# A change to a kernel

A Trainium2 kernel in raw Bass. Each change is traced through the code before it is run; then its result is given, and at the end why.

## The inputs

From the reference program:

~~~python
D_MODEL = 1024
BATCH = 1
SEQ = 256
DEPTH = 2
GRID_W = 64
CTX_LEN = 256
HEAD_DIM = 64
BLK = 128
WINDOW = 128
ROPE_THETA = 10000.0
EPS = 1e-6
NEG = -1e30
N_HEADS_A = 8
N_KV_A = 2
GROUP_A = N_HEADS_A // N_KV_A
N_HEADS_B = 8
N_KV_B = 2
GROUP_B = N_HEADS_B // N_KV_B
QA_W = N_HEADS_A * HEAD_DIM
KVA_W = N_KV_A * HEAD_DIM
QB_W = N_HEADS_B * HEAD_DIM
KVB_W = N_KV_B * HEAD_DIM
IN_AB = QA_W + 2 * KVA_W + QB_W + 2 * KVB_W
AB_SPLITS = (QA_W, QA_W + KVA_W, QA_W + 2 * KVA_W, QA_W + 2 * KVA_W + QB_W, QA_W + 2 * KVA_W + QB_W + KVB_W)
MIX_AB = QA_W + QB_W
N_HEADS_C = 8
DV_C = 2 * HEAD_DIM
IN_C = 3 * N_HEADS_C * DV_C
MIX_C = N_HEADS_C * DV_C
N_GROUPS = 4
EXPERTS_PER_GROUP = 8
N_EXPERTS = N_GROUPS * EXPERTS_PER_GROUP
TOP_K = 2
D_EXPERT = 512
N_EVEN = (DEPTH + 1) // 2
N_ODD = DEPTH // 2
NSA_HEADS = 8
NSA_KV_GROUPS = 2
NSA_HEAD_DIM = 64
NSA_BRANCHES = 3
CMP_BLOCK = 32
CMP_STRIDE = 16
CMP_HIDDEN = 256
SEL_BLOCK = 64
N_SELECT = 16
N_LOCAL = 2
MLA_HEADS = 8
def setup_inputs(seed=0):
    out = dict(first_inputs(seed))
    for name, value in second_inputs(seed + 1).items():
        if name != "x":
            out[name + "_2"] = value
    return out
def setup_inputs(seed=0):
    import zlib
    import numpy as np
    out = dict(_drawn_inputs(seed))
    spreads = {}
    factors = {'norm_mix': 3.235,
     'qn_a': 8.0,
     'kn_a': 8.0,
     'sink_a': 8.0,
     'qn_b': 8.0,
     'kn_b': 8.0,
     'qn_c': 6.568,
     'kn_c': 6.87,
     'lam_c': 2.722,
     'b_group': 5.61,
     'b_expert': 8.0,
     'cmp_pos_k_2': 7.8,
     'mla_q_norm_2': 8.0,
     'mla_kv_norm_2': 3.194,
     'nsa_out_norm_2': 4.353,
     'mla_out_norm_2': 4.192,
     'mlp_norm_2': 2.843}
    for name, (base, spread) in spreads.items():
        noise = np.random.default_rng([zlib.crc32(name.encode()), seed]).standard_normal(out[name].shape)
        drawn = base * np.exp(spread * noise) if base else spread * noise
        out[name] = __import__('jax').numpy.asarray(drawn.astype(out[name].dtype))
    for name, factor in factors.items():
        out[name] = (out[name] * factor).astype(out[name].dtype)
    return out
~~~

## The kernel

This version passes the check below. Parts that the changes do not touch are left out, as marked.

~~~python
from contextlib import ExitStack, contextmanager
import numpy as np
import concourse.bass as bass
from concourse import mybir
P = 128
D = 1024
KB = D // P
DEPTH = 2
SEQ = 256
CTX = 256
TOK = SEQ + CTX
HD = 64
NEG = -1e30
EPS = 1e-6
GROUPS, PER_GROUP, EXPERTS = 4, 8, 32
# ... lines 16 to 20 left out
SCALE = HD ** -0.5
MLA_D = 96
# ... lines 23 to 41 left out
    at, out = 0, {}
    for name, width in spec:
# ... lines 44 to 48 left out
    part = np.arange(P)
# ... lines 50 to 53 left out
    half = HD // 2
    inv = (np.float32(10000.0) ** (-np.arange(0, half, 2, dtype=np.float32) / half)).astype(np.float32)
    rows, cols = np.repeat(np.arange(4, dtype=np.float32), 64), np.tile(np.arange(64, dtype=np.float32), 4)
# ... lines 57 to 78 left out
    def __init__(self, sem, unit=1):
        self.sem, self.unit, self.n, self.laps = sem, unit, 0, []
    def value(self, back=0):
        value = (self.n - back) * self.unit
        if not self.laps:
            return max(value, 0)
        for i, per in self.laps:
            if per:
                value = value + i * (per * self.unit)
        return value
    def next(self, more=1):
        self.n += more
        return self.value()
# ... lines 92 to 103 left out
def build(nc, t):
    f32, i32 = mybir.dt.float32, mybir.dt.int32
    ALU, ACT, AX = mybir.AluOpType, mybir.ActivationFunctionType, mybir.AxisListType.X
# ... lines 107 to 109 left out
    with ctx:
        def sb(name, shape, dt=f32):
            return ctx.enter_context(nc.sbuf_tensor(name, shape, dt))
        def sem(name):
            return ctx.enter_context(nc.semaphore(name))
        par, con = sb("par", [P, par_w]), sb("con", [P, con_w])
        ring = sb("ring", [P, RING, CHUNK])
        X = sb("X", [P, 4, D])
        hT = sb("hT", [P, KB, TOK])
        gate = sb("gate", [P, 2, 2, D])
        rows = sb("rows", [P, 4, D])
        arena = sb("arena", [P, 18432])
        psum = ctx.enter_context(nc.psum_tensor("psum", [P, 8, 512], f32))
        def pa(name, at=0, width=None):
            o, w = par_at[name]
            return par[:, o + at:o + at + (width or w - at)]
        def co(name, at=0, width=None):
            o, w = con_at[name]
            return con[:, o + at:o + at + (width or w - at)]
# ... lines 129 to 133 left out
        gain8 = sb("gain8", [P, 6, HD])
        nsink = sb("nsink", [P, 8])
        lam = sb("lam", [P, 8])
# ... lines 137 to 139 left out
        scaler = sb("scaler", [P, 4, P])
        mhalf = sb("mhalf", [P, 8])
# ... lines 142 to 153 stand in the diff
        SQ, TX, TA, TB = rows[:, 1, 0:512], rows[:, 1, 512:1024], rows[:, 2, 0:512], rows[:, 2, 512:1024]
        KDUP = [rows[:, 3, 0:256], rows[:, 3, 256:512]]
        TMP = rows[:, 3, 512:1024]
        hrow = arena[:, 0:4096].rearrange("p (t n) -> p t n", t=4)
        facc = arena[:, 4096:8192].rearrange("p (t n) -> p t n", t=4)
        xgT = arena[:, 8192:10240].rearrange("p (b k n) -> p b k n", b=2, k=KB)
        pick = arena[:, 10240:11264].rearrange("p (b t n) -> p b t n", b=2, t=4)
        share = arena[:, 11264:12288].rearrange("p (b t n) -> p b t n", b=2, t=4)
# ... lines 162 to 168 left out
        PR = arena[:, 0:2 * IN2].rearrange("p (t n) -> p t n", t=2)
# ... lines 170 to 183 left out
        VM = spare[:, 2048:3072].rearrange("p (t n) -> p t n", t=2)
# ... lines 185 to 195 left out
        zeroed = sem("zeroed")
        loaded = [sem(f"loaded{i}") for i in range(RING)]
        used = sem("used")
        mm_v, v_free = sem("mm_v"), sem("v_free")
        mm_a, a_free = sem("mm_a"), sem("a_free")
        v_step, a_step, p_step = sem("v_step"), sem("a_step"), sem("p_step")
        c_ready, mod_row = sem("c_ready"), sem("mod_row")
        x_tile = sem("x_tile")
        x_ready, ss_ready, rs_done, xn_ready, gain_ready = (sem(n) for n in ("x_ready", "ss_ready", "rs_done", "xn_ready", "gain_ready"))
# ... lines 205 to 210 stand in the diff
        mod_loaded, mod_free, mod_product, mod_taken = (sem(n) for n in ("mod_loaded", "mod_free", "mod_product", "mod_taken"))
        diag_ready = sem("diag_ready")
        rounds_ready = sem("rounds_ready")
        late = [{n: sem(f"late_{n}{l}") for n in ("loaded", "free", "product", "v", "a", "step", "round", "added")} for l in range(2)]
        def row(src, off, n):
            return src[off:off + n]
        def cols512(w, c):
# ... lines 218 to 251 stand in the diff
                nk = P * (m + 1)
                q = [qT2[:, h // 2, P * m:P * m + P] for h in range(8)]
                out.append(dict(nk=16, heads=list(range(8)), mask=(0, co("cmp_add", at=16 * m, width=16)), sink=None, dv=HD, scale=SCALE,
                                scores=[(q[h], kC[:, h // 4, h % 2, :]) for h in range(8)], pv_all=vBD,
                                gate=(m, 0), keep=co("cmp_keep", at=16 * m, width=1), out=oA[:, m, 0:512], first=True))
                for kind in ("sel", "win", "mla"):
                    w = 0 if kind == "sel" else 1
                    for h0 in range(0, 8, 1024 // nk):
                        hs = list(range(h0, h0 + 1024 // nk))[:8]
                        g = dict(nk=nk, heads=hs, mask=(P * m, co("causal")), sink=None, dv=HD)
                        if kind == "mla":
                            g.update(scale=MLA_SCALE, out=oA[:, m, 512 + HD * h0:512 + HD * (hs[-1] + 1)],
                                     scores=[(qM[0:MLA_D, h, P * m:P * m + P], kM[0:MLA_D, h, 0:nk]) for h in hs],
                                     pv=[[VM[:, b, HD * h:HD * h + HD] for b in range(m + 1)] for h in hs])
                        else:
                            v0 = VW2 if w else VS2
                            g.update(scale=SCALE, out=oA[:, m, HD * h0:HD * (hs[-1] + 1)], gate=(m, 1 + w), first=False,
                                     scores=[(q[h], kSW[:, w, h // 4, h % 2, 0:nk]) for h in hs],
                                     pv=[[PR[:, b, v0 + HD * (h // 4):v0 + HD * (h // 4) + HD] for b in range(m + 1)] for h in hs])
                        out.append(g)
            return out
        AB = [dict(norm=[(0, 8, 0)], v=None, q=(0, 4, 0), k=None),
              dict(norm=[(0, 2, 1), (4, 4, 2)], v=(128, 128, 0), q=(256, 2, 4), k=(0, 0)),
              dict(norm=[(0, 4, 2), (4, 2, 3)], v=(384, 128, 128), q=(0, 2, 6), k=(256, 2))]
        def width(g):
            return g["nk"] * len(g["heads"])
        def flat(bank):
            return psum[:, bank:bank + 2, :].rearrange("p a n -> p (a n)")
        block = ctx.enter_context(nc.Block())
        @block.gpsimd
# ... lines 282 to 288 stand in the diff
            def rsqrt(out, total, n):
                pool.tensor_scalar(out, total, EPS * n, None, ALU.add).then_inc(p_step, 1)
# ... lines 291 to 295 left out
            def rsqrt_heads(jobs, n, width=8):
# ... lines 297 to 300 left out
            def pads2():
# ... lines 302 to 304 left out
                pool.memset(hv, 0.0).then_inc(zeroed, 1)
            def latents():
                for m in range(2):
                    rsqrt_heads(1, 256, 1)
                    rsqrt_heads(1, P, 1)
# ... lines 310 to 321 stand in the diff
                rsqrt_rows(2)
                if not l:
# ... lines 324 to 329 left out
        def _(act):
# ... lines 331 to 335 left out
            turned = Tally(att_t)
            job = [0]
            own = {}
            def so_far(sem):
                return own.setdefault(sem.name, Tally(sem)).next()
# ... lines 341 to 368 left out
            def norm(n, which, tiles):
                act.wait_ge(gain_ready, n + 1)
                for k in range(1, KB, 2):
                    act.wait_ge(mm_a, jobs.next())
                    bank = next_bank()
                    for a, b, r in [(0, 256, 1), (256, 512, 0)] if len(tiles) == 4 else [(0, 256, 0)]:
                        inst = act.activation(hT[:, k, a:b], bank[:, a:b], ACT.Identity,
                                              bias=modT[:, 24 * which + k, r:r + 1], scale=gain[:, which, k, r:r + 1])
                    inst.then_inc(a_free, 1)
                    act.wait_ge(a_free, so_far(a_free))
            def turned2(g):
                for k in range(1, KB, 2):
                    act.wait_ge(mm_a, jobs.next())
                    bank = next_bank()
                    act.activation(hT[:, k, 0:SEQ], bank[:, 0:SEQ], ACT.Copy, scale=g2[:, g + k:g + k + 1]).then_inc(a_free, 1)
                    act.wait_ge(a_free, so_far(a_free))
            def norm2(n, g):
# ... lines 386 to 392 stand in the diff
                    act.activation(kSW[64:128, which, :, 1, cols], k[64:128], ACT.Copy).then_inc(a_free, 1)
                    act.wait_ge(a_free, so_far(a_free))
                for c in range(4):
                    for m in range(2):
                        cols = slice(P * m, P * m + P)
                        act.wait_ge(mm_a, jobs.next())
                        bank = next_bank()
                        if c == 0:
                            act.activation(qT2[:, :, cols], bank.rearrange("p (h n) -> p h n", h=4), ACT.Copy).then_inc(a_free, 1)
# ... lines 402 to 445 left out
            def heads_ab():
                for j in range(12):
                    cols = slice(P * (j % 4), P * (j % 4) + P)
                    b = AB[j // 4]
                    act.wait_ge(mm_a, jobs.next())
                    bank = next_bank()
                    _, nq, q0 = b["q"]
# ... lines 453 to 462 stand in the diff
                for c in range(4):
                    for tile in range(4) if c >= 2 else (2, 3):
                        act.wait_ge(mm_a, jobs.next())
# ... lines 466 to 474 stand in the diff
                            act.wait_ge(a_free, so_far(a_free))
            def attention(groups):
                def exps(g):
                    act.wait_ge(att_m, exps_in.next())
                    b, nk, heads = (exps_in.n - 1) % 4, g["nk"], len(g["heads"])
                    s = psum[:, 2 * (b % 2):2 * (b % 2) + 2, :].rearrange("p a n -> p (a n)")
                    if g["sink"] is not None:
                        act.activation(esink[:, b, 0:heads], mx[:, b, 0:heads], ACT.Exp)
                    for u in range(heads):
                        inst = act.activation(probs[:, b % 2, nk * u:nk * u + nk], s[:, nk * u:nk * u + nk], ACT.Exp,
                                              bias=nbias[:, b, u:u + 1], scale=g["scale"], accum_out=psums[:, b, u:u + 1])
                    inst.then_inc(att_e, 1)
                    act.wait_ge(att_e, so_far(att_e))
                exps(groups[0])
                for n in range(len(groups)):
                    act.wait_ge(att_t, turned.next())
                    if width(groups[n]) == 1024:
                        act.activation(probsT[:, (turned.n - 1) % 2, 512:1024], psum[:, 5, :], ACT.Copy).then_inc(att_ta, 1)
                        act.wait_ge(att_ta, so_far(att_ta))
                    else:
                        act.activation(mark[:, 1:2], par[:, 0:1], ACT.Copy).then_inc(att_ta, 1)
# ... lines 496 to 501 stand in the diff
                act.wait_ge(exp_ready, so_far(exp_ready))
            def outputs_T(nt, gains=None):
                for k in range(1, KB, 2):
                    act.wait_ge(mm_a, jobs.next())
                    bank = next_bank()
                    scale = 1.0 if gains is None else gains[:, 0:1]
                    act.activation(hT[:, k, 0:P * nt], bank[:, 0:P * nt], ACT.Copy, scale=scale).then_inc(a_free, 1)
                    act.wait_ge(a_free, so_far(a_free))
            def moe(l):
# ... lines 511 to 514 left out
                for tile in range(nt):
                    inst = act.activation(route[:, 1, tile, 0:4], route[:, 0, tile, 0:4], ACT.Exp,
                                          bias=route[:, 2, tile, 0:1], accum_out=route[:, 2, tile, 1:2])
# ... lines 518 to 551 left out
                with laps(act, nt, {product: 5 * EXPERTS, mine: 3 * EXPERTS}) as r:
                    with act.If(count > r):
                        with laps(act, EXPERTS, {product: 5, mine: 3}):
# ... lines 555 to 558 left out
                            act.activation(siluG, psum[:, 4, :], ACT.Silu).then_inc(s["a"], 1)
                            act.wait_ge(s["a"], so_far(s["a"]))
                            act.wait_ge(s["product"], product.next(2))
                            act.activation(ySlot[:, 0:512], psum[:, 7, :], ACT.Copy).then_inc(s["a"], 1)
                            act.wait_ge(s["a"], so_far(s["a"]))
                            product.n += 1
                    act.end_ifs()
            start()
# ... lines 567 to 575 stand in the diff
            squares([0, 1, 2, 3])
            chunks.n += 8
            norm(2, 0, [0, 1, 2, 3])
            act.wait_ge(x_ready, 2)
# ... lines 580 to 586 stand in the diff
            for l in range(DEPTH):
                norm2(4 + 2 * l, G_ATTN + KB * l)
# ... lines 589 to 591 left out
                attention(groups_2())
# ... lines 593 to 599 left out
        def _(dve):
            jobs, chunks = Tally(mm_v), Tally(used)
            heads_done, norms_done = Tally(hs_done), Tally(rs_done)
            scored, expd, turned, valued = Tally(att_s), Tally(att_e), Tally(att_t), Tally(att_pv)
# ... lines 604 to 606 left out
            def so_far(sem):
                return own.setdefault(sem.name, Tally(sem)).next()
            def next_bank():
                job[0] += 1
                return psum[:, (job[0] - 1) % 4, :]
            def gains2():
                for name, at, n in (("attn_norm", G_ATTN, D), ("q_norm", G_Q, 256), ("kv_norm", G_KV, P),
                                    ("mix_norm", G_MIX, 512), ("mlp_norm", G_MLP, D)):
                    w = par_at[name][1]
                    inst = dve.tensor_scalar(g2[:, at:at + w], pa(name), n ** 0.5, None, ALU.mult)
                inst.then_inc(v_step, 1)
                dve.wait_ge(v_step, so_far(v_step))
# ... lines 619 to 625 stand in the diff
            def mod_gains(l, w):
                g = pa(("norm_mix", "norm_ffn")[w], at=KB * l, width=KB)[:, :, None].to_broadcast([P, KB, 2])
                dve.tensor_scalar(scale1[:, w, :, :], modT[:, 8 + 24 * w:16 + 24 * w, :], 1.0, D ** 0.5, ALU.add, ALU.mult).then_inc(v_step, 1)
# ... lines 629 to 639 left out
            def with_bias(l, c, bank):
                bias = pa("b_mod", at=6 * KB * l, width=6 * KB)[:, bass.ds(4 * c, 4), None].to_broadcast([P, 4, 2])
# ... lines 642 to 766 left out
            def attention(groups):
# ... lines 768 to 780 left out
                        dve.tensor_scalar(nbias[:, b, 0:heads], mx[:, b, 0:heads], -g["scale"], None, ALU.mult).then_inc(att_m, 1)
# ... lines 782 to 784 left out
                        dve.scalar_tensor_tensor(nbias[:, b, 0:heads], mx[:, b, 0:heads], -g["scale"], nsink[:, h:h + heads], ALU.mult, ALU.min).then_inc(v_step, 1)
# ... lines 786 to 788 left out
                def evac(g):
                    dve.wait_ge(att_t, turned.next())
                    w = min(512, width(g))
                    dve.tensor_copy(probsT[:, (turned.n - 1) % 2, 0:w], psum[:, 4, 0:w]).then_inc(att_tv, 1)
                    dve.wait_ge(att_tv, so_far(att_tv))
                def output(g):
                    dve.wait_ge(att_pv, valued.next())
                    dve.wait_ge(att_e, expd.next())
                    b, heads, dv = (valued.n - 1) % 4, len(g["heads"]), g["dv"]
                    den = psums[:, b, 0:heads]
# ... lines 799 to 801 left out
                    dve.reciprocal(rden[:, b, 0:heads], den).then_inc(v_step, 1)
                    dve.wait_ge(v_step, so_far(v_step))
                    o = psum[:, 6 + b % 2, 0:heads * dv].rearrange("p (u n) -> p u n", u=heads)
                    r = rden[:, b, 0:heads]
# ... lines 806 to 808 left out
                    if "gate" in g:
                        m, branch = g["gate"]
# ... lines 811 to 824 stand in the diff
                        dve.tensor_tensor(g["out"], g["out"], rows[:, 3, 0:heads * dv], ALU.add).then_inc(att_o, 1)
                        dve.wait_ge(att_o, so_far(att_o))
                    else:
                        dve.tensor_tensor(g["out"].rearrange("p (u n) -> p u n", u=heads), o,
                                     rden[:, b, 0:heads, None].to_broadcast([P, heads, dv]), ALU.mult).then_inc(att_o, 1)
                        dve.wait_ge(att_o, so_far(att_o))
                maxima(groups[0])
                for n in range(len(groups)):
                    if n + 1 < len(groups):
                        maxima(groups[n + 1])
                    evac(groups[n])
# ... lines 836 to 842 stand in the diff
                dve.tensor_tensor(LP[:, 0:128].rearrange("p (a n) -> p a n", a=2), lp[:, 0:4:2, :], lp[:, 1:4:2, :], ALU.mult).then_inc(v_step, 1)
                dve.wait_ge(v_step, so_far(v_step))
                dve.tensor_reduce(lam[:, 0:2], LP[:, 0:128].rearrange("p (a n) -> p a n", a=2), AX, ALU.add).then_inc(routed, 1)
                dve.wait_ge(routed, so_far(routed))
                dve.wait_ge(exp_ready, exp_in.next())
                dve.tensor_tensor(lam[:, 4:5], lam[:, 2:3], lam[:, 3:4], ALU.subtract).then_inc(v_step, 1)
                dve.wait_ge(v_step, so_far(v_step))
                dve.tensor_scalar(lam[:, 6:7], lam[:, 4:5], LAM_INIT, None, ALU.add).then_inc(v_step, 1)
                dve.wait_ge(v_step, so_far(v_step))
            def rms_rows(heads, scratch):
                o = [oA[:, tile, :].rearrange("p (h n) -> p h n", h=heads) for tile in range(2)]
                at = [1 + (heads_done.n + tile) % 2 for tile in range(2)]
# ... lines 855 to 865 left out
            def outputs_T(nt, gains=None):
                for k in range(0, KB, 2):
                    dve.wait_ge(mm_v, jobs.next())
                    bank = next_bank()
                    if gains is None:
                        inst = dve.tensor_copy(hT[:, k, 0:P * nt], bank[:, 0:P * nt])
                    else:
                        inst = dve.tensor_scalar(hT[:, k, 0:P * nt], bank[:, 0:P * nt], gains[:, 0:1], None, ALU.mult)
                    inst.then_inc(v_free, 1)
                    dve.wait_ge(v_free, so_far(v_free))
# ... lines 876 to 1258 left out
            def final_norm():
                dve.wait_ge(rs_done, norms_done.next())
                dve.wait_ge(final_in, 16)
                for m in range(2):
                    dve.tensor_scalar(rows[:, m, :], X[:, 2 + m, :], rstd[:, 0, m:m + 1], D ** 0.5, ALU.mult, ALU.mult).then_inc(v_step, 1)
                    dve.wait_ge(v_step, so_far(v_step))
                    dve.tensor_tensor(rows[:, m, :], rows[:, m, :], arena[:, 0:D], ALU.mult).then_inc(x_ready, 1)
# ... lines 1266 to 1271 left out
                mod_rows(c)
                mod_columns(0, c)
# ... lines 1274 to 1290 stand in the diff
            moe(1)
            for l in range(DEPTH):
# ... lines 1293 to 1296 left out
                attention(groups_2())
# ... lines 1298 to 1305 left out
        def _(pe):
            v_done, a_done = Tally(v_free), Tally(a_free)
            vi, ai, chunk = [0], [0], [0]
            chunk_in = [Tally(s, 16) for s in loaded]
            xn, rws, outs, picks = Tally(xn_ready), Tally(rows_ready), Tally(att_o), Tally(pick_ready)
            expd, tv, ta = Tally(att_e), Tally(att_tv), Tally(att_ta)
            mixed, choice = Tally(mod_row), Tally(chosen)
            def v_bank():
                v_done.n += 1
                vi[0] += 1
                return psum[:, (vi[0] - 1) % 4, :]
            def a_bank():
                a_done.n += 1
                ai[0] += 1
                return psum[:, 4 + (ai[0] - 1) % 4, :]
# ... lines 1321 to 1330 left out
            def transpose(out, in_):
                return pe.transpose(out, in_, ident)
# ... lines 1333 to 1432 left out
            def attention(groups):
                pe.wait_ge(v_free, v_done.value())
                pe.wait_ge(a_free, a_done.value())
                base = att_n[0]
                att_n[0] += len(groups)
                def scores(n):
                    g = groups[n]
                    if base + n >= 2:
                        pe.wait_ge(att_e, base + n - 1)
                    s = psum[:, 2 * ((base + n) % 2):2 * ((base + n) % 2) + 2, :].rearrange("p a n -> p (a n)")
                    for u, (q, k) in enumerate(g["scores"]):
                        inst = pe.matmul(s[:, g["nk"] * u:g["nk"] * u + g["nk"]], q, k, start=True, stop=True)
                    inst.then_inc(att_s, 1)
                def turn(n):
                    pe.wait_ge(att_e, base + n + 1)
                    if base + n:
                        pe.wait_ge(att_tv, base + n)
                        pe.wait_ge(att_ta, base + n)
                    p = probs[:, (base + n) % 2, :]
                    for b in range(width(groups[n]) // P):
                        inst = transpose(psum[:, 4 + b // 4, P * (b % 4):P * (b % 4) + P], p[:, P * b:P * b + P])
                    inst.then_inc(att_t, 1)
                def values(n):
                    g = groups[n]
                    pe.wait_ge(att_tv, base + n + 1)
                    pe.wait_ge(att_ta, base + n + 1)
                    if base + n >= 2:
                        pe.wait_ge(att_o, base + n - 1)
                    pT, dv, b = probsT[:, (base + n) % 2, :], g["dv"], 0
                    o = psum[:, 6 + (base + n) % 2, :]
                    if "pv_all" in g:
                        inst = pe.matmul(o, pT[:, 0:P], g["pv_all"].rearrange("p h n -> p (h n)"), start=True, stop=True)
                    for u, vs in enumerate(g.get("pv", [])):
                        for m, vb in enumerate(vs):
                            inst = pe.matmul(o[:, dv * u:dv * u + dv], pT[:, P * b:P * b + P], vb, start=m == 0, stop=m == len(vs) - 1)
                            b += 1
                    inst.then_inc(att_pv, 1)
                scores(0)
                for n in range(len(groups)):
                    if n + 1 < len(groups):
                        scores(n + 1)
                    if n:
                        values(n - 1)
# ... lines 1476 to 1495 stand in the diff
                for c in range(2):
                    w = k512(weights(2))
# ... lines 1498 to 1669 left out
            def turn(parts):
                pe.wait_ge(rows_ready, rws.next())
                for part in parts:
                    pe.wait_ge(a_free, a_done.value(back=3))
                    bank = a_bank()
                    for j, x in enumerate(part):
                        inst = transpose(bank[0:x.shape[-1], P * j:P * j + P], x)
                    inst.then_inc(mm_a, 1)
# ... lines 1678 to 1762 left out
            def mlp():
# ... lines 1764 to 1785 left out
                for c in range(16):
                    w = weights(1)[0].rearrange("p (k n) -> p k n", k=2)
                    for f in range(2):
                        for m in range(2):
                            for h in range(2):
# ... lines 1791 to 1794 left out
                                elif f and c == 15:
                                    inst.then_inc(mm_v, 1)
# ... lines 1797 to 1799 left out
            for c in (0, 2):
                mod_products(c)
# ... lines 1802 to 1808 stand in the diff
            moe(0)
            for c in range(PAIRS // 2, MOD_BLOCKS, 2):
                mod_products(c)
                mod_folds(c)
# ... lines 1813 to 1819 stand in the diff
                norm(2)
                project2()
                compress()
                attention(groups_2())
# ... lines 1824 to 1936 left out
    heads = np.concatenate([g[n][0] for n in ("qn_a", "kn_a", "qn_b", "kn_b", "qn_c", "kn_c")])
# ... lines 1938 to 1970 left out
~~~

## The check

Each version is built for the chip and then run in the instruction-level simulator with its race detector on. The run must end, and the outputs must be finite and agree with the reference within bounds. A version can fail by a data race, a semaphore race, a deadlock, NaN or inf, wrong values, a read of memory that it has not written, or a refusal by the build. The simulator fills memory that was never written with NaN and refuses most reads of bytes that still belong to an earlier tile. The race detector takes semaphore waits and drains, with what follows from them, as order. Queue order serves between TensorE's matmuls and transposes, except in the row-tile case below; on another engine it does not order a compute instruction's write after an earlier compute instruction's read, whatever the distance. It also counts as data races, when nothing orders them, two engines on one PSUM bank and 32-partition quadrant, reads included; two matmuls from different row tiles of one tiling mode into one bank and quadrant; and two Pool instructions in which different Q7 cores both read or both write the same 16 partitions, the cores being counted from each operand's start partition. A wait on an engine's compute instruction covers its earlier compute instructions. Most reads of SBUF or PSUM bytes last written under another tensor's name are refused, padding included.

## Change 1, to the kernel above

~~~diff
--- before.py
+++ after.py
@@ -142,12 +142,14 @@
         nbias, psums, esink, rden, mx = (sb(n, [P, 4, 8]) for n in ("nbias", "psums", "esink", "rden", "mx"))
         mrow = arena[:, 9216:10240].rearrange("p (b n) -> p b n", b=2)
         qT = arena[:, 0:4096].rearrange("p (h n) -> p h n", h=8)
-        kP = arena[:, 4096:8192].rearrange("p (g s n) -> p g s n", g=4, s=2)
+        kD = arena[:, 4096:6144].rearrange("p (g n) -> p g n", g=4)
         vA = arena[:, 8192:9216].rearrange("p (t n) -> p t n", t=4)
         probs = arena[:, 12288:14336].rearrange("p (b n) -> p b n", b=2)
         probsT = arena[:, 14336:16384].rearrange("p (b n) -> p b n", b=2)
+        probs_ab = [arena[:, o:o + 1024] for o in (12288, 13312, 6144, 7168)]
+        probs_c = [arena[:, o:o + 1024] for o in (12288, 13312, 2048, 3072)]
         oA = rows
-        qP = arena[:, 0:4096].rearrange("p (h s n) -> p h s n", h=8, s=2)
+        qC = arena[:, 0:2048].rearrange("p (h n) -> p h n", h=8)
         kT = arena[:, 4096:8192].rearrange("p (h n) -> p h n", h=8)
         vC = arena[:, 8192:12288].rearrange("p (t n) -> p t n", t=4)
         R = [rows[:, 0, 0:512], rows[:, 0, 512:1024]]
@@ -205,6 +207,10 @@
         hs_ready, hs_done, rows_ready = sem("hs_ready"), sem("hs_done"), sem("rows_ready")
         att_s, att_m, att_e, att_t, att_tv, att_ta, att_pv, att_o = (
             sem(n) for n in ("att_s", "att_m", "att_e", "att_t", "att_tv", "att_ta", "att_pv", "att_o"))
+        ab_scored, ab_biased, ab_exp, ab_rden, ab_scaled, ab_turned, ab_tv, ab_ta, ab_pv, ab_out = (
+            sem("ab_" + n) for n in ("scored", "biased", "exp", "rden", "scaled", "turned", "tv", "ta", "pv", "out"))
+        c_scored, c_biased, c_exp, c_rden, c_scaled, c_mixed, c_turned, c_ta, c_pv, c_out = (
+            sem("c_" + n) for n in ("scored", "biased", "exp", "rden", "scaled", "mixed", "turned", "ta", "pv", "out"))
         routed, exp_ready, chosen, pick_ready, sil_ready = (
             sem(n) for n in ("routed", "exp_ready", "chosen", "pick_ready", "sil_ready"))
         final_in, c_in = sem("final_in"), sem("c_in")
@@ -218,34 +224,23 @@
             return [w[512 * h:512 * h + 512, 512 * c:512 * c + 512].rearrange("(k p) n -> p k n", p=P) for h in range(2)]
         def rows256(w, c):
             return w[256 * c:256 * c + 256, :].rearrange("(k p) n -> p k n", p=P)
-        def groups_ab():
+        def steps_ab():
             out = []
-            for tile in (2, 3):
-                for p in range(8):
-                    out.append(dict(tile=tile, nk=512, heads=[2 * p, 2 * p + 1]))
-            for tile in (0, 1):
-                for p in range(4):
-                    out.append(dict(tile=tile, nk=256, heads=list(range(4 * p, 4 * p + 4))))
+            for tile in (2, 3, 0, 1):
+                nk = 512 if tile >= 2 else 256
+                wide = 512 // nk
+                for kind in range(2):
+                    for j in range(4 // wide):
+                        out.append(dict(tile=tile, nk=nk, wide=wide, kind=kind, pair=j * wide, kv=2 * kind + j * wide // 2,
+                                        first=j == 0, last=j == 4 // wide - 1, unit=len(out), head=2 * j * wide))
+            unit = -1
             for g in out:
-                tile, nk = g["tile"], g["nk"]
-                g["scores"] = [(qT[:, h // 2, P * tile:P * tile + P], kP[:, h // 4, h % 2, 0:nk]) for h in g["heads"]]
-                local = tile >= 2 and g["heads"][0] < 8
-                g["mask"] = (256, co("window", 256 * (tile - 2), 256)) if local else None
-                g["sink"] = g["heads"][0] if g["heads"][0] < 8 else None
-                g["pv"] = [[vA[:, b, HD * (h // 4):HD * (h // 4) + HD] for b in range(nk // P)] for h in g["heads"]]
-                g["dv"], g["out"] = HD, oA[:, tile, HD * g["heads"][0]:HD * (g["heads"][-1] + 1)]
-                g["scale"] = SCALE
+                unit += g["first"]
+                g["unit"] = unit
             return out
-        def groups_c():
-            out = []
-            for tile in (0, 1):
-                for h in range(8):
-                    out.append(dict(
-                        nk=512, heads=[h, h], mask=None, sink=None, dv=P, scale=SCALE, diff=True,
-                        scores=[(qP[:, h, s, P * tile:P * tile + P], kT[:, h, :]) for s in range(2)],
-                        pv=[[vC[:, b, P * h:P * h + P] for b in range(4)]] * 2,
-                        out=oA[:, tile, P * h:P * h + P]))
-            return out
+        AB_STEPS = steps_ab()
+        AB_WIDE = sum(g["nk"] == 512 for g in AB_STEPS)
+        C_STEPS = [(tile, h) for tile in range(2) for h in range(8)]
         def groups_2():
             out = []
             for m in (0, 1):
@@ -282,7 +277,6 @@
         def _(pool):
             pool.dma_start(con[:, :], t["consts"]).then_inc(consts_in, 16)
             pool.memset(cpad[:, :, :], 0.0).then_inc(zeroed, 1)
-            pool.memset(kP, 0.0).then_inc(zeroed, 1)
             pool.memset(mhalf[:, :], -0.5).then_inc(p_step, 1)
             ss, hs, step = Tally(ss_ready), Tally(hs_ready), Tally(p_step)
             step.n = 1
@@ -310,12 +304,26 @@
             def pads():
                 pool.wait_ge(x_ready, 2)
                 rsqrt_rows(4)
-                pool.memset(qP, 0.0).then_inc(zeroed, 1)
+            def scale_ab():
+                for n, g in enumerate(AB_STEPS):
+                    pool.wait_ge(ab_rden, n + 1)
+                    nk = g["nk"]
+                    for u in range(2 * g["wide"]):
+                        p = probs_ab[n % 4][:, nk * u:nk * u + nk]
+                        inst = pool.tensor_scalar(p, p, rden[:, n % 4, u:u + 1], None, ALU.mult)
+                    inst.then_inc(ab_scaled, 1)
+            def scale_c():
+                for n in range(len(C_STEPS)):
+                    pool.wait_ge(c_rden, n + 1)
+                    p = probs_c[n % 4][:, 512:1024]
+                    pool.tensor_scalar(p, p, rden[:, n % 4, 1:2], None, ALU.mult).then_inc(c_scaled, 1)
             rsqrt_rows(4)
             rsqrt_heads(12, HD)
+            scale_ab()
             rsqrt_rows(4)
             pads()
             rsqrt_heads(2 * 2 + 2 * 4, HD)
+            scale_c()
             rsqrt_heads(2, P)
             rsqrt_rows(2)
             for l in range(DEPTH):
@@ -386,7 +394,7 @@
                 squares([2, 3])
                 turned2(g)
             def project2(l):
-                act.wait_ge(zeroed, 4)
+                act.wait_ge(zeroed, 2)
                 def halves(bank, which, cols):
                     k = bank[:, 0:256].rearrange("p (g n) -> p g n", g=2)
                     act.activation(kSW[0:64, which, :, 0, cols], k[0:64], ACT.Copy)
@@ -453,10 +461,7 @@
                     inst = act.activation(qT[:, q0:q0 + nq, cols], bank[:, 0:P * nq].rearrange("p (h n) -> p h n", h=nq), ACT.Copy)
                     if b["k"]:
                         g0 = b["k"][1]
-                        ks = bank[:, 256:512].rearrange("p (g n) -> p g n", g=2)
-                        act.wait_ge(zeroed, 2)
-                        act.activation(kP[0:64, g0:g0 + 2, 0, cols], ks[0:64], ACT.Copy)
-                        inst = act.activation(kP[64:128, g0:g0 + 2, 1, cols], ks[64:128], ACT.Copy)
+                        inst = act.activation(kD[:, g0:g0 + 2, cols], bank[:, 256:512].rearrange("p (g n) -> p g n", g=2), ACT.Copy)
                     inst.then_inc(a_free, 1)
                     act.wait_ge(a_free, so_far(a_free))
             def heads_c():
@@ -466,9 +471,7 @@
                         bank = next_bank().rearrange("p (h n) -> p h n", h=4)
                         if c < 2:
                             cols = slice(P * (tile - 2), P * (tile - 2) + P)
-                            act.wait_ge(zeroed, 3)
-                            act.activation(qP[0:64, 4 * c:4 * c + 4, 0, cols], bank[0:64], ACT.Copy)
-                            act.activation(qP[64:128, 4 * c:4 * c + 4, 1, cols], bank[64:128], ACT.Copy).then_inc(a_free, 1)
+                            act.activation(qC[:, 4 * c:4 * c + 4, cols], bank, ACT.Copy).then_inc(a_free, 1)
                             act.wait_ge(a_free, so_far(a_free))
                         else:
                             act.activation(kT[:, 4 * c - 8:4 * c - 4, P * tile:P * tile + P], bank, ACT.Copy).then_inc(a_free, 1)
@@ -496,6 +499,51 @@
                         act.wait_ge(att_ta, so_far(att_ta))
                     if n + 1 < len(groups):
                         exps(groups[n + 1])
+            def attention_ab():
+                def exps(n):
+                    g, b = AB_STEPS[n], n % 4
+                    act.wait_ge(ab_biased, n + 1)
+                    nk, heads = g["nk"], 2 * g["wide"]
+                    s = flat(2 * (n % 2))
+                    if not g["kind"]:
+                        act.activation(esink[:, b, 0:heads], mx[:, b, 0:heads], ACT.Exp)
+                    for u in range(heads):
+                        inst = act.activation(probs_ab[b][:, nk * u:nk * u + nk], s[:, nk * u:nk * u + nk], ACT.Exp,
+                                              bias=nbias[:, b, u:u + 1], accum_out=psums[:, b, u:u + 1])
+                    inst.then_inc(ab_exp, 1)
+                def evac(n):
+                    if AB_STEPS[n]["nk"] == 512:
+                        act.wait_ge(ab_turned, n + 1)
+                        act.activation(probsT[:, n % 2, 512:1024], psum[:, 5, :], ACT.Copy).then_inc(ab_ta, 1)
+                def finish(g):
+                    act.wait_ge(ab_pv, g["unit"] + 1)
+                    cols = slice(P * g["tile"], P * g["tile"] + P)
+                    act.activation(hT[:, 4 * g["kind"]:4 * g["kind"] + 4, cols],
+                                   psum[:, 6 + g["unit"] % 2, :].rearrange("p (k n) -> p k n", k=4), ACT.Copy).then_inc(ab_out, 1)
+                exps(0)
+                exps(1)
+                for n in range(len(AB_STEPS)):
+                    evac(n)
+                    if n + 2 < len(AB_STEPS):
+                        exps(n + 2)
+                    if n >= 2 and AB_STEPS[n - 2]["last"]:
+                        finish(AB_STEPS[n - 2])
+                finish(AB_STEPS[-1])
+            def attention_c():
+                def exps(n):
+                    b = n % 4
+                    act.wait_ge(c_biased, n + 1)
+                    for u in range(2):
+                        inst = act.activation(probs_c[b][:, 512 * u:512 * u + 512], psum[:, 2 * (n % 2) + u, :], ACT.Exp,
+                                              bias=nbias[:, b, u:u + 1], accum_out=psums[:, b, u:u + 1])
+                    inst.then_inc(c_exp, 1)
+                exps(0)
+                exps(1)
+                for n in range(len(C_STEPS)):
+                    act.wait_ge(c_turned, n + 1)
+                    act.activation(probsT[:, n % 2, 0:512], psum[:, 4 + n % 2, :], ACT.Copy).then_inc(c_ta, 1)
+                    if n + 2 < len(C_STEPS):
+                        exps(n + 2)
             def lam_exp():
                 act.wait_ge(routed, routing.next())
                 act.activation(lam[:, 2:4], lam[:, 0:2], ACT.Exp).then_inc(exp_ready, 1)
@@ -567,9 +615,8 @@
             lam_exp()
             norm(0, 0, [0, 1, 2, 3])
             heads_ab()
-            attention(groups_ab())
+            attention_ab()
             chunks.n += 24 + 6
-            outputs_T(4)
             gates(0)
             chunks.n += 4
             moe(0)
@@ -580,7 +627,7 @@
             gates(1)
             heads_c()
             chunks.n += 12
-            attention(groups_c())
+            attention_c()
             outputs_T(2, sub8)
             chunks.n += 4
             moe(1)
@@ -619,7 +666,9 @@
             def init():
                 dve.wait_ge(params_in, 16)
                 dve.wait_ge(consts_in, 16)
-                dve.tensor_scalar(gain8[:, :, :], pa("head_gain").rearrange("p (a n) -> p a n", a=6), HD ** 0.5, None, ALU.mult)
+                gains = pa("head_gain").rearrange("p (a n) -> p a n", a=6)
+                dve.tensor_scalar(gain8[:, 0:6:2, :], gains[:, 0:6:2, :], HD ** 0.5 * SCALE, None, ALU.mult)
+                dve.tensor_scalar(gain8[:, 1:6:2, :], gains[:, 1:6:2, :], HD ** 0.5, None, ALU.mult)
                 dve.tensor_scalar(nsink[:, :], pa("sink"), -1.0, None, ALU.mult)
                 dve.tensor_scalar(sub8[:, :], pa("subln"), (1 - LAM_INIT) * 128 ** 0.5, None, ALU.mult).then_inc(v_step, 1)
                 dve.wait_ge(v_step, so_far(v_step))
@@ -811,14 +860,7 @@
                         h = g["heads"][0]
                         dve.tensor_tensor(r, r, gs[:, m, 3 * h + branch:3 * (h + heads - 1) + branch + 1:3], ALU.mult).then_inc(v_step, 1)
                         dve.wait_ge(v_step, so_far(v_step))
-                    if g.get("diff"):
-                        dve.tensor_tensor(rden[:, b, 1:2], rden[:, b, 1:2], lam[:, 6:7], ALU.mult).then_inc(v_step, 1)
-                        dve.wait_ge(v_step, so_far(v_step))
-                        dve.tensor_scalar(TA2, o[:, 1, :], rden[:, b, 1:2], None, ALU.mult).then_inc(v_step, 1)
-                        dve.wait_ge(v_step, so_far(v_step))
-                        dve.scalar_tensor_tensor(g["out"], o[:, 0, :], rden[:, b, 0:1], TA2, ALU.mult, ALU.subtract).then_inc(att_o, 1)
-                        dve.wait_ge(att_o, so_far(att_o))
-                    elif "gate" in g and not g["first"]:
+                    if "gate" in g and not g["first"]:
                         part = rows[:, 3, 0:heads * dv].rearrange("p (u n) -> p u n", u=heads)
                         dve.tensor_tensor(part, o, r[:, :, None].to_broadcast([P, heads, dv]), ALU.mult).then_inc(v_step, 1)
                         dve.wait_ge(v_step, so_far(v_step))
@@ -836,7 +878,86 @@
                     if n:
                         output(groups[n - 1])
                 output(groups[-1])
-            TA2 = arena[:, 16384:16512]
+            def attention_ab():
+                def maxima(n):
+                    g, b = AB_STEPS[n], n % 4
+                    dve.wait_ge(ab_scored, n + 1)
+                    nk, heads = g["nk"], 2 * g["wide"]
+                    s = flat(2 * (n % 2)).rearrange("p (u n) -> p u n", u=heads)
+                    if g["kind"]:
+                        dve.tensor_reduce(nbias[:, b, 0:heads], s, AX, ALU.max, negate=True).then_inc(ab_biased, 1)
+                        return
+                    if g["tile"] >= 2:
+                        at = P if g["tile"] == 2 else 0
+                        part = s[:, :, CTX + at:CTX + at + P]
+                        m = co("window", at=SEQ * (g["tile"] - 2) + at, width=P)
+                        dve.tensor_tensor(part, part, m[:, None, :].to_broadcast([P, heads, P]), ALU.add).then_inc(v_step, 1)
+                        dve.wait_ge(v_step, so_far(v_step))
+                    dve.tensor_reduce(mx[:, b, 0:heads], s, AX, ALU.max, negate=True).then_inc(v_step, 1)
+                    dve.wait_ge(v_step, so_far(v_step))
+                    sink = nsink[:, g["head"]:g["head"] + heads].rearrange("p (t s) -> p s t", s=2)
+                    top, bias = (x[:, b, 0:heads].rearrange("p (s t) -> p s t", s=2) for x in (mx, nbias))
+                    dve.tensor_tensor(bias, top, sink, ALU.min).then_inc(v_step, 1)
+                    dve.wait_ge(v_step, so_far(v_step))
+                    dve.tensor_tensor(top, bias, sink, ALU.subtract).then_inc(ab_biased, 1)
+                def inverse(n):
+                    g, b = AB_STEPS[n], n % 4
+                    heads = 2 * g["wide"]
+                    dve.wait_ge(ab_exp, n + 1)
+                    den = psums[:, b, 0:heads]
+                    if not g["kind"]:
+                        dve.tensor_tensor(den, den, esink[:, b, 0:heads], ALU.add).then_inc(v_step, 1)
+                        dve.wait_ge(v_step, so_far(v_step))
+                    dve.reciprocal(rden[:, b, 0:heads], den).then_inc(ab_rden, 1)
+                def evac(n):
+                    dve.wait_ge(ab_turned, n + 1)
+                    if AB_STEPS[n]["nk"] == 512:
+                        dve.tensor_copy(probsT[:, n % 2, 0:512], psum[:, 4, :]).then_inc(ab_tv, 1)
+                    else:
+                        dve.tensor_copy(probsT[:, n % 2, :], flat(4)).then_inc(ab_tv, 1)
+                maxima(0)
+                maxima(1)
+                inverse(0)
+                for n in range(len(AB_STEPS)):
+                    if n + 2 < len(AB_STEPS):
+                        maxima(n + 2)
+                    if n + 1 < len(AB_STEPS):
+                        inverse(n + 1)
+                    evac(n)
+            def attention_c():
+                def maxima(n):
+                    dve.wait_ge(c_scored, n + 1)
+                    s = flat(2 * (n % 2)).rearrange("p (u n) -> p u n", u=2)
+                    dve.tensor_reduce(nbias[:, n % 4, 0:2], s, AX, ALU.max, negate=True).then_inc(c_biased, 1)
+                def inverse(n):
+                    b = n % 4
+                    dve.wait_ge(c_exp, n + 1)
+                    dve.reciprocal(rden[:, b, 0:2], psums[:, b, 0:2]).then_inc(v_step, 1)
+                    dve.wait_ge(v_step, so_far(v_step))
+                    dve.tensor_tensor(rden[:, b, 1:2], rden[:, b, 1:2], lam[:, 6:7], ALU.mult).then_inc(c_rden, 1)
+                def mix(n):
+                    p = probs_c[n % 4]
+                    dve.wait_ge(c_scaled, n + 1)
+                    dve.scalar_tensor_tensor(p[:, 0:512], p[:, 0:512], rden[:, n % 4, 0:1], p[:, 512:1024], ALU.mult, ALU.subtract).then_inc(c_mixed, 1)
+                def result(n):
+                    tile, h = C_STEPS[n]
+                    dve.wait_ge(c_pv, n + 1)
+                    dve.tensor_copy(oA[:, tile, P * h:P * h + P], psum[:, 6 + n % 2, 0:P]).then_inc(c_out, 1)
+                last = len(C_STEPS)
+                maxima(0)
+                maxima(1)
+                inverse(0)
+                for n in range(last):
+                    mix(n)
+                    if n + 2 < last:
+                        maxima(n + 2)
+                    if n + 1 < last:
+                        inverse(n + 1)
+                    if n >= 2:
+                        result(n - 2)
+                result(last - 2)
+                result(last - 1)
+                dve.wait_ge(c_out, last)
             LP = arena[:, 16512:17024]
             def differential():
                 lp = pa("lam").rearrange("p (a n) -> p a n", a=4)
@@ -1274,17 +1395,16 @@
             mod_gains(0, 0)
             norm(0, 0, [0, 1, 2, 3])
             heads_ab()
-            attention(groups_ab())
+            attention_ab()
             mod_rows(10)
             mod_columns(0, 10)
-            outputs_T(4)
             gate_diagonals(0)
             add_output(0, [0, 1, 2, 3])
             moe(0)
             mod_rest()
             norm(2, 0, [0, 1, 2, 3])
             heads_c()
-            attention(groups_c())
+            attention_c()
             rms_rows(8, [arena[:, 16384:17408], arena[:, 17408:18432]])
             outputs_T(2, sub8)
             add_output(0, [2, 3])
@@ -1476,20 +1596,107 @@
                     turn(n)
                 values(len(groups) - 1)
                 pe.wait_ge(att_o, att_n[0])
+            def attention_ab():
+                pe.wait_ge(v_free, v_done.value())
+                pe.wait_ge(a_free, a_done.value())
+                def half(x, s):
+                    return x[64 * s:64 * s + 64]
+                def scores(n):
+                    g = AB_STEPS[n]
+                    nk, cols = g["nk"], slice(P * g["tile"], P * g["tile"] + P)
+                    if n >= 2:
+                        pe.wait_ge(ab_exp, n - 1)
+                    for t in range(g["wide"]):
+                        for s in range(2):
+                            inst = pe.matmul(psum[:, 2 * (n % 2) + s, nk * t:nk * t + nk], half(qT, s)[:, 4 * g["kind"] + g["pair"] + t, cols],
+                                             half(kD, s)[:, g["kv"], 0:nk], start=True, stop=True)
+                    inst.then_inc(ab_scored, 1)
+                def evacuated(n):
+                    pe.wait_ge(ab_tv, n)
+                    pe.wait_ge(ab_ta, min(n, AB_WIDE))
+                def turn(n):
+                    pe.wait_ge(ab_scaled, n + 1)
+                    if n:
+                        evacuated(n)
+                    p = probs_ab[n % 4]
+                    for b in range(8):
+                        inst = transpose(psum[:, 4 + b // 4, P * (b % 4):P * (b % 4) + P], p[:, P * b:P * b + P])
+                    inst.then_inc(ab_turned, 1)
+                def values(n):
+                    g = AB_STEPS[n]
+                    evacuated(n + 1)
+                    if g["first"] and g["unit"] >= 2:
+                        pe.wait_ge(ab_out, g["unit"] - 1)
+                    blocks, wide = g["nk"] // P, g["wide"]
+                    pT = probsT[:, n % 2, :].rearrange("p (s t b n) -> p s t b n", s=2, t=wide, b=blocks)
+                    o = psum[:, 6 + g["unit"] % 2, P * g["pair"]:P * (g["pair"] + wide)]
+                    v = HD * g["kv"]
+                    for b in range(blocks):
+                        for s in range(2):
+                            inst = pe.matmul(half(o, s), vA[:, b, v:v + HD], pT[:, s, :, b, :], start=b == 0, stop=b == blocks - 1)
+                    if g["last"]:
+                        inst.then_inc(ab_pv, 1)
+                scores(0)
+                scores(1)
+                for n in range(len(AB_STEPS)):
+                    if n + 2 < len(AB_STEPS):
+                        scores(n + 2)
+                    turn(n)
+                    if n:
+                        values(n - 1)
+                values(len(AB_STEPS) - 1)
+            def attention_c():
+                pe.wait_ge(v_free, v_done.value())
+                pe.wait_ge(a_free, a_done.value())
+                def scores(n):
+                    tile, h = C_STEPS[n]
+                    if n >= 2:
+                        pe.wait_ge(c_exp, n - 1)
+                    for s in range(2):
+                        x = slice(64 * s, 64 * s + 64)
+                        inst = pe.matmul(psum[:, 2 * (n % 2) + s, :], qC[x, h, P * tile:P * tile + P], kT[x, h, :], start=True, stop=True)
+                    inst.then_inc(c_scored, 1)
+                def turn(n):
+                    pe.wait_ge(c_mixed, n + 1)
+                    if n >= 2:
+                        pe.wait_ge(c_ta, n - 1)
+                    for b in range(4):
+                        inst = transpose(psum[:, 4 + n % 2, P * b:P * b + P], probs_c[n % 4][:, P * b:P * b + P])
+                    inst.then_inc(c_turned, 1)
+                def values(n):
+                    h = C_STEPS[n][1]
+                    pe.wait_ge(c_ta, n + 1)
+                    if n >= 2:
+                        pe.wait_ge(c_out, n - 1)
+                    for b in range(4):
+                        inst = pe.matmul(psum[:, 6 + n % 2, 0:P], probsT[:, n % 2, P * b:P * b + P], vC[:, b, P * h:P * h + P], start=b == 0, stop=b == 3)
+                    inst.then_inc(c_pv, 1)
+                scores(0)
+                scores(1)
+                for n in range(len(C_STEPS)):
+                    if n + 2 < len(C_STEPS):
+                        scores(n + 2)
+                    turn(n)
+                    if n:
+                        values(n - 1)
+                values(len(C_STEPS) - 1)
+                pe.wait_ge(c_out, len(C_STEPS))
             def output(tiles, rows_in, gates_of=None):
                 nt = len(tiles)
-                pe.wait_ge(rows_ready, rws.next(rows_in))
-                for k in range(KB):
-                    if k % 2:
-                        pe.wait_ge(a_free, a_done.value(back=3))
-                        bank = a_bank()
-                    else:
-                        pe.wait_ge(v_free, v_done.value(back=3))
-                        bank = v_bank()
-                    for m in range(nt):
-                        inst = transpose(bank[:, P * m:P * m + P], oA[:, m, P * k:P * k + P])
-                    inst.then_inc(mm_a if k % 2 else mm_v, 1)
-                if gates_of is not None:
+                if gates_of is None:
+                    pe.wait_ge(rows_ready, rws.next(rows_in))
+                    for k in range(KB):
+                        if k % 2:
+                            pe.wait_ge(a_free, a_done.value(back=3))
+                            bank = a_bank()
+                        else:
+                            pe.wait_ge(v_free, v_done.value(back=3))
+                            bank = v_bank()
+                        for m in range(nt):
+                            inst = transpose(bank[:, P * m:P * m + P], oA[:, m, P * k:P * k + P])
+                        inst.then_inc(mm_a if k % 2 else mm_v, 1)
+                else:
+                    pe.wait_ge(ab_out, 8)
                     gates(gates_of)
                 pe.wait_ge(v_free, v_done.value())
                 pe.wait_ge(a_free, a_done.value())
@@ -1802,7 +2009,7 @@
                 mod_folds(c)
             norm(4)
             heads(3, lambda c: all4, turn_ab, modulate=True)
-            attention(groups_ab())
+            attention_ab()
             mod_products(10)
             mod_folds(10)
             output(all4, 0, gates_of=0)
@@ -1813,7 +2020,7 @@
             norm(4)
             gates(1)
             heads(6, lambda c: [2, 3] if c < 2 else all4, turn_c)
-            attention(groups_c())
+            attention_c()
             output([2, 3], 2)
             moe(1)
             for l in range(DEPTH):
~~~

### Trace

1. The hunks, in order.
- Arena views: `kP` becomes `kD` at 4096:6144. `probs_ab` is at 12288, 13312, 6144 and 7168; `probs_c` is at 12288, 13312, 2048 and 3072; `qC` is at 0:2048.
- Twenty semaphores, `ab_*` and `c_*`.
- `groups_ab` and `groups_c` give way to `AB_STEPS` and `C_STEPS`.
- Pool: the `kP` and `qP` memsets go; `scale_ab` and `scale_c` arrive.
- ACT: `zeroed` 4 becomes 2, `kD` and `qC` copies are unpadded, and new attention loops arrive, of which the AB one writes `hT`.
- DVE: SCALE goes into `gain8`, the diff branch goes, and new loops arrive; the first `outputs_T(4)` goes.
- PE: K=64 score matmuls, column-split values, and `output` without transposes for AB.

2. AB steps. Tiles 2 and 3 have nk=512, wide=1: 8 steps each. Tiles 0 and 1 have wide=2: 4 each. That gives 24 steps, `AB_WIDE`=16, and units 0..7 with last steps 3, 7, 11, 15, 17, 19, 21, 23. For wide=2, j=1, `kv=2*kind+1` and pair=2, so heads 4..7 of the kind use the second KV head, as `h//4` did.

3. Does one `kD` copy hold the right keys? The old code took rows 0:64 and 64:128 of the same bank for head parities 0 and 1, so the bank already held K on both halves. `half(qT, s)` at `4*kind+pair+t` is head 2*(pair+t)+s. Partitions match, 0:64 or 64:128 on both operands, so no zero padding is needed.

4. Row tiles. s=0 and s=1 are different row tiles, and the Trainium skill says different row tiles may not write one PSUM bank at once. The output is `psum[:, 2 * (n % 2) + s, ...]`, so each row tile owns its own bank. Step n reuses step n-2's bank in the same row tile, after `pe.wait_ge(ab_exp, n - 1)`. The C scores use the same layout.

5. Layout. Flat column is 512*s + nk*t, so u = s*wide+t. `probsT` is split `(s t b n)`, which agrees. The sink is viewed `(t s) -> s t` from `head=2*j*wide`, which also agrees. The negated maximum, `min` with -sink, then `bias - (-sink)` gives sink-M, which `esink` exponentiates.

6. Scale. Activations drop `scale`, while even `gain8` entries take SCALE. The head list is qn_a, kn_a, qn_b, kn_b, qn_c, kn_c, so the even ones are the queries. The sink was outside the scale before and still is.

7. The mask now covers half: tile 2 gets keys 128..255, tile 3 keys 0..127. Is the other half zero? For tile 2, queries and keys 0..127 differ by at most 127, inside WINDOW=128 if the window is two-sided. The table's construction is left out; its name and the separate `causal` table fit a two-sided one.

8. Values. `half(o, s)` puts s=0 on partitions 0:64 and s=1 on 64:128, with K=128. Two groups are open in one bank, but in different quadrants, and the Trainium skill's PSUM page calls those independent. A later pair's `start` clears bits only; finished columns keep their data. For wide=2, rhs is [128,2,128] and out [64,256]: 256 elements each. Whether the builder wants equal ranks is not printed.

9. Banks 4 and 5. `turn(n)` waits `ab_tv>=n` and `ab_ta>=min(n,16)`. At n=16 DVE starts copying both banks and overwrites the `probsT` half ACT wrote at step 14; `ab_turned>=17` follows PE's `values(14)`, issued in trip 15. That is covered. At n=23, `ab_ta>=16` is final.

10. Reuse of `probs_ab[b]` at step n+4. ACT waits `ab_biased>=n+5`; DVE issues that `maxima` after `evac(n+1)` waited `ab_turned>=n+2`. So `turn(n)` has finished, and Pool's `ab_scaled` came before it. `rden` at n+4 is written after `ab_turned>=n+3`. ACT's reuse of `psums` and `esink` waits for a DVE increment later than `inverse(n)`. `nbias` and `mx` reuse follows `ab_exp>=n+1`.

11. Same-engine hazards on DVE. C's `mix(n)` reads `rden[:, n%4, 0:1]`, and `inverse(n+4)` writes it. Queue order would not serve, but `inverse(n+1)` waits `v_step` on a later instruction, which covers `mix(n)`. AB's successive `nbias` reduces are separated by `ab_exp`, which follows `ab_biased`.

12. Pool. The list is `rsqrt_heads(12, HD)`, `scale_ab()`, `rsqrt_rows(4)`, matching heads, attention, next norm; C matches too. In-place `tensor_scalar` is SBUF only. Pool's read follows `ab_rden`, itself after `ab_exp`.

13. Deadlock by hand. Trip 0: PE `scores(2)` needs `ab_exp>=1`, from the prologue; DVE has `inverse(0)` done, Pool scales, `turn(0)` runs. Trip 21: `values(20)`, unit 6, needs `ab_out>=5`. ACT finishes unit 4 in its trip 19, after `ab_pv>=5` from `values(17)` in PE trip 18; ACT's `exps(21)` before it needs `scores(21)` in PE trip 19. No cycle. At the end, finishes after trips up to 23 reach step 21, and the last call step 23: `ab_out` reaches 8.

14. C trips. `values(n-1)` needs `c_out>=n-2`, given by `result(n-3)` in DVE trip n-1, which needs `values(n-3)`. `turn(n)` needs `mix(n)`, which heads DVE's trip n. The tail results 14 and 15 give `c_out=16`. ACT's `exps(n+4)` follows `c_turned>=n+3`. The result is (p0*r0 - p1*r1*lam)V, as before by linearity.

15. `hT`. Finish copies rows (s, dim) and columns (pair, token) to blocks 4*kind+pair, which is the transposed feature order. PE's earlier reads of `hT` precede `ab_pv`; `output` waits `ab_out` 8 before gates and products. The removed `outputs_T(4)` took four jobs per side on both producer and consumer, so the modulo-4 bank counters stay aligned.

16. After AB, `mod_products(10)` comes with no `ab_out` wait. Could it touch bank 6 or 7 under ACT's finish? Its body is left out. Its consumers `mod_rows` and `mod_columns` are on DVE, whose `next_bank` is 0..3. Those banks are clear: `turn(23)` waited `ab_scaled` 24, hence `ab_exp` 24. Banks 4 and 5 were waited in `values(23)`. This remains the thinnest place.

17. Leftover counts. `att_*` now start at zero for `groups_2` on all engines alike, with `att_n` also zero. `zeroed` has two increments left, cpad and `hv`, and project2 waits for 2. Other waits on these may lie in lines left out.

18. Weighing: no printed line shows a fault. The riskiest new access is the split score matmul, closed by the `+ s` in its bank index; behind it stand the modulation banks after AB and the rank of the wide rhs, both resting on unprinted lines. The forecast is a pass.

Verdict before the run: it passes the check (chance of passing: 76 in 100).

### Result

The version passed the check. It also gave the right result on a Trainium2 chip.

## Why change 1 passed

A near version failed with a data race:

~~~text
PsumBankConflict: PSUM bank conflict (core 0): PE WRITE(psum) and the earlier Activation READ(psum) both use PSUM bank 6, partitions 0-31, and nothing orders them: the earlier instruction is Activation instruction #135 and engine PE is only synchronized with Activation instructions through #134.
Prior Instruction I-591 : ACT Activation wait:S[ab_pv]>=7 out=[dt.float32@hT_set+128:[[4096, 128], [512, 4], [1, 128]]] in=[dt.float32@psum_set+3072:[[4096, 128], [1, 512]], 0, 1, 0] func=ActivationFunctionType.Copy  update:S[ab_out]++1
[cut]
~~~

From that version to this one:

~~~diff
--- before.py
+++ after.py
@@ -1697,6 +1697,6 @@
                         inst.then_inc(mm_a if k % 2 else mm_v, 1)
                 else:
+                    pe.wait_ge(ab_out, 8)
                     gates(gates_of)
-                    pe.wait_ge(ab_out, 8)
                 pe.wait_ge(v_free, v_done.value())
                 pe.wait_ge(a_free, a_done.value())
~~~

The easiest place to break is the end of `attention_ab` on PE. Unlike `attention_c`, which ends in `pe.wait_ge(c_out, len(C_STEPS))`, it ends with `values(23)` and no wait on the last two `finish` reads of banks 6 and 7. PE's own latest wait is `pe.wait_ge(ab_out, g["unit"] - 1)` for unit 7: `ab_out>=6`, covering units 0 to 5. The `a_free` tally does not count `finish`.

`pe.wait_ge(ab_out, 8)` before `gates(gates_of)` covers units 6 and 7. The near version put it after `gates`. Its message names ACT #135, with `ab_pv>=7`, source offset 3072 = 6*512 and destination `hT`+128: unit 6, tile 1, bank 6. PE was ordered only through #134, likely unit 5's `finish`. The PE writer is not named. The modulation calls precede both placements, and the moved wait crosses only `gates(gates_of)`, so the write is in `gates`; its body is left out, but `a_bank` does rotate over banks 4 to 7.

The deciding rule, from the check's statement and the Trainium skill's PSUM page, is that two engines on one bank and quadrant need an order. The race detector also counts reads. The old kernel ended attention with `pe.wait_ge(att_o, att_n[0])`. The passing version also ran correctly on the chip; no chip run of the near version is shown.

The trace in hindsight. Step 15 decided it, though for another buffer: it quotes "`output` waits `ab_out` 8 before gates and products" for `hT` and does not say that the same wait guards banks 6 and 7. Step 18 instead ranked the split score matmul first, and step 16 called the modulation banks the thinnest place. 

Steps 7, 8, 16 and 17 rested on left-out lines or builder behaviour: the window table, the rank of the wide right-hand side, the banks of `mod_products(10)` and `mod_folds(10)`, and other `zeroed` waits. The run settles these for this version: the values agree, the build accepts the shapes, and no conflict or deadlock appears.

To carry over. When attention output moves from one engine's PSUM read to another's and the closing wait is dropped, find the last wait the TensorE queue holds on the new reader, and check that the full count comes before the next TensorE write that can land in those banks.
